# A change to a kernel

A Trainium2 kernel in Tile. Each change is traced through the code before it is run; then its result is given, and at the end why.

## The inputs

From the reference program:

~~~python
D_MODEL = 1024
BATCH = 1
SEQ = 2048
DEPTH = 1
CTX_LEN = 256
GRID_W = 64
ATT_HEADS = 8
ATT_KV_HEADS = 2
ATT_GROUP = ATT_HEADS // ATT_KV_HEADS
ATT_HEAD_DIM = 64
ATT_WIDTH = ATT_HEADS * ATT_HEAD_DIM
ATT_KV_WIDTH = ATT_KV_HEADS * ATT_HEAD_DIM
AXIS_DIM = ATT_HEAD_DIM // 2
ROPE_THETA = 10000.0
Q_BLOCK = 128
HG_HEADS = 4
HG_HEAD_DIM = 128
HG_WIDTH = HG_HEADS * HG_HEAD_DIM
MIX_WIDTH = ATT_WIDTH + HG_WIDTH
CHUNK = 64
D_FF = ((8 * D_MODEL // 3 + 255) // 256) * 256
EPS = 1e-6
IN_SIZES = (ATT_WIDTH, ATT_KV_WIDTH, ATT_KV_WIDTH, HG_WIDTH, HG_WIDTH, HG_WIDTH, HG_WIDTH, HG_WIDTH)
IN_COLS = sum(IN_SIZES)
IN_SPLIT_IDX = tuple(int(v) for v in np.cumsum(IN_SIZES)[:-1])
kernel_name = "hymba_gqa_hgrn2_prefix_dit_block"
_drawn_inputs = setup_inputs
def setup_inputs(seed: int = 0) -> dict:
    key = jax.random.key(seed)
    ks = jax.random.split(key, 17)
    nrm = lambda k, shape, s: jax.random.normal(k, shape, jnp.float32) * s
    return {
        "x": nrm(ks[0], (BATCH, SEQ, D_MODEL), 1.0),
        "c": nrm(ks[1], (BATCH, D_MODEL), 1.0),
        "ctx": nrm(ks[2], (BATCH, CTX_LEN, D_MODEL), 1.0),
        "c_ctx": nrm(ks[3], (D_MODEL,), 1.0),
        "w_mod": nrm(ks[4], (DEPTH, D_MODEL, 6 * D_MODEL), 0.5 * D_MODEL ** -0.5),
        "b_mod": nrm(ks[5], (DEPTH, 6 * D_MODEL), 0.02),
        "g_norm1": 1.0 + nrm(ks[6], (DEPTH, D_MODEL), 0.02),
        "w_in": nrm(ks[7], (DEPTH, D_MODEL, IN_COLS), D_MODEL ** -0.5),
        "g_q": 1.0 + nrm(ks[8], (DEPTH, ATT_HEAD_DIM), 0.02),
        "g_k": 1.0 + nrm(ks[9], (DEPTH, ATT_HEAD_DIM), 0.02),
        "lb_raw": nrm(ks[10], (DEPTH + 1, 2, HG_WIDTH), 0.5),
        "g_hg": 1.0 + nrm(ks[11], (DEPTH, HG_HEAD_DIM), 0.02),
        "w_out": nrm(ks[12], (DEPTH, MIX_WIDTH, D_MODEL), MIX_WIDTH ** -0.5),
        "g_norm2": 1.0 + nrm(ks[13], (DEPTH, D_MODEL), 0.02),
        "w_gu": nrm(ks[14], (DEPTH, D_MODEL, 2 * D_FF), D_MODEL ** -0.5),
        "w_down": nrm(ks[15], (DEPTH, D_FF, D_MODEL), D_FF ** -0.5),
        "g_final": 1.0 + nrm(ks[16], (D_MODEL,), 0.02),
    }
def setup_inputs(seed=0):
    import zlib
    import numpy as np
    out = dict(_drawn_inputs(seed))
    spreads = {}
    factors = {'ctx': 8.0,
     'c_ctx': 7.014,
     'g_norm1': 8.0,
     'g_q': 8.0,
     'g_k': 8.0,
     'lb_raw': 8.0,
     'g_hg': 8.0,
     'g_norm2': 8.0,
     'g_final': 2.861}
    for name, (base, spread) in spreads.items():
        noise = np.random.default_rng([zlib.crc32(name.encode()), seed]).standard_normal(out[name].shape)
        drawn = base * np.exp(spread * noise) if base else spread * noise
        out[name] = __import__('jax').numpy.asarray(drawn.astype(out[name].dtype))
    for name, factor in factors.items():
        out[name] = (out[name] * factor).astype(out[name].dtype)
    return out
~~~

## The kernel

This version passes the check below. Parts that the changes do not touch are left out, as marked.

~~~python
from contextlib import ExitStack
import numpy as np
import concourse.bass as bass
import concourse.tile as tile
from concourse import mybir
from concourse._compat import with_exitstack
F32 = mybir.dt.float32
F32R = mybir.dt.float32r
I32 = mybir.dt.int32
AF = mybir.ActivationFunctionType
ALU = mybir.AluOpType
AX = mybir.AxisListType
P = 128
D = 1024
KT = D // P
# ... lines 16 to 22 left out
NCH = T // P
# ... lines 24 to 27 left out
SP = 1
# ... lines 29 to 53 left out
def block_kernel(ctx: ExitStack, tc: tile.TileContext, a: dict, out: bass.AP, dbg=None):
# ... lines 55 to 57 left out
    def pool(stack, name, bufs=1, space=None, side=None):
        kw = dict(name=name, bufs=bufs, reuse_waits="tile", side=side)
        if space is not None:
            kw["space"] = space
        return stack.enter_context(tc.tile_pool(**kw))
# ... lines 63 to 80 left out
    NHF = NFF // 2
# ... lines 82 to 108 left out
        rw = sp.tile([P, 512], F32, tag=tag, name=f"rw_{name}", **({"bufs": QE} if tag == "qe" else {}))[:32, :P]
# ... lines 110 to 173 left out
    with ExitStack() as st:
# ... lines 175 to 189 left out
        def load_w(pieces):
            i = nchunk[0]
            nchunk[0] += 1
            ws = wst_p.tile([P, KT, 256], F32, tag="wst", name=f"ws{i}")
# ... lines 194 to 211 left out
        with ExitStack() as p1:
            ps_x = pool(p1, "ps_x", 4, PSUM)
            xh = pool(p1, "xh", 2)
            for gr in list(range(1, NTOK // 256)) + [0]:
                if gr == 0:
# ... lines 217 to 219 left out
                    xp2 = pool(p1, "xp3", 2, side="right")
# ... lines 221 to 224 left out
                for j in range(2):
# ... lines 226 to 234 left out
                    nc.vector.tensor_scalar(xt, xt, rs, None, op0=ALU.mult)
                    xs.append(xt)
                if gr == WL[0]:
                    first.append(load_w([(C_K, 256)]))
                if gr == WL[1]:
                    first.append(load_w([(C_HQ, 256)]))
                mo = 2 if gr == 0 else 0
                for kk in range(KT // 2):
                    pt = ps_x.tile([P, 512], F32, tag="t", name=f"xT{gr}_{kk}")
                    for i in range(2):
                        for j, xt in enumerate(xs):
# ... lines 246 to 249 left out
                    for i in range(2):
# ... lines 251 to 255 left out
                        else:
                            nc.vector.tensor_scalar(hh[:, cs], pt[:, cs], modc[:, mo, k:k + 1],
                                                    modc[:, mo + 1, k:k + 1], op0=ALU.mult, op1=ALU.add)
# ... lines 259 to 261 left out
                    (nc.vector if kk == 3 else nc.gpsimd).tensor_tensor(
                        hT[b][1][:, 2 * kk:2 * kk + 2, o:o + 256], hv, f32v(hi), op=ALU.subtract)
        evF = pool(st, "evF", 1, side="right")
        qp = pool(st, "qp", 1, side="right")
        ps_t = pool(st, "ps_t", 2, PSUM)
        ps_q = pool(st, "ps_q", 2, PSUM)
# ... lines 268 to 272 left out
        nc.vector.tensor_scalar(gqk[:, 0, :], gqk[:, 0, :], -ASCALE, None, op0=ALU.mult)
        def mod_chunk(j):
# ... lines 275 to 278 left out
            nc.vector.tensor_scalar(acc, wm[:, 0, :], sc[:, 0, 0:1], None, op0=ALU.mult)
            for k in range(1, KT):
                nc.vector.scalar_tensor_tensor(acc, wm[:, k, :], sc[:, k, 0:1], acc,
                                               op0=ALU.mult, op1=ALU.add)
# ... lines 283 to 289 left out
            nc.vector.tensor_tensor(row, row, pm[:1, :256], op=ALU.add)
            nc.sync.dma_start(modrow[:1, j * 256:(j + 1) * 256], row)
            yield
        def mm_cols(pm, w, b, c0):
            n = sizes[b]
            for k in range(KT):
                for i, (wi, hi) in enumerate(((0, 0), (0, 1), (1, 0))):
# ... lines 297 to 305 left out
        def both(e, pm):
            nc.scalar.activation(e, pm[:, 256:], AF.Copy)
            nc.vector.tensor_tensor(e, e, pm[:, :256], op=ALU.add)
# ... lines 309 to 319 left out
        def jobs_f(h, w):
            t0 = 0
            for b, n in enumerate(sizes):
                ft = evF.tile([P, 512, 2], F32, tag="ft", name=f"ft{h}{b}")
                for d in range(2):
# ... lines 325 to 328 left out
                    nc.vector.tensor_scalar(ft[:, :n, d], ft[:, :n, d], lbc[:, 1, dh:dh + 1],
                                            lbc[:, 0, dh:dh + 1], op0=ALU.mult, op1=ALU.add)
# ... lines 331 to 334 left out
        def tiles_of(ctx_too):
            t = 0
            for b, n in enumerate(sizes):
# ... lines 338 to 349 left out
        def jobs_g(c, w):
            for b, j, t in tiles_of(False):
# ... lines 352 to 357 left out
                nc.vector.tensor_tensor(e3, e3, ghg[:, None, :].to_broadcast([P, 2, P]), op=ALU.mult)
# ... lines 359 to 378 left out
        def qk_side(t, c):
# ... lines 380 to 385 left out
            raw = e[:, n:2 * n]
            src = s_qraw[c, lt * P:(lt + 1) * P, :] if isq else s_kraw[t * P:(t + 1) * P, :]
            nc.sync.dma_start(raw, src)
# ... lines 389 to 393 left out
            nc.scalar.activation(e[:, :n], raw, AF.Square)
            ss = sm.tile([P, 4], F32, tag="ss4", name=f"ss{name}")
            nc.vector.tensor_reduce(ss[:, :nh], hv(e[:, :n]), axis=AX.X, op=ALU.add)
# ... lines 397 to 399 left out
            nc.vector.tensor_tensor(x, hv(raw), rs[:, :, None].to_broadcast([P, nh, 64]), op=ALU.mult)
            nc.vector.tensor_tensor(x, x, gqk[:, 0 if isq else 1, None, :].to_broadcast([P, nh, 64]),
                                    op=ALU.mult)
            if lt is not None:
                y = hv(raw)
                y5 = raw.rearrange("p (h g s d) -> p h g s d", g=2, s=2, d=16)
                x5 = e[:, :n].rearrange("p (h g s d) -> p h g s d", g=2, s=2, d=16)
                sn = cs[:, 1, :].rearrange("p (g s d) -> p g s d", g=2, s=2)
                for g in range(2):
                    for s in range(2):
                        nc.vector.tensor_tensor(
                            y5[:, :, g, s, :], x5[:, :, g, 1 - s, :],
                            sn[:, g, s, :][:, None, :].to_broadcast([P, nh, 16]), op=ALU.mult)
                yield
                nc.gpsimd.tensor_tensor(x, x, cs[:, 0, None, :].to_broadcast([P, nh, 64]), op=ALU.mult)
                nc.vector.tensor_tensor(x, x, y, op=ALU.add)
            yield
            if isq:
                sk = qp.tile([P, 512], F32R, tag="sk", name=f"s{name}", bufs=SK)
                nc.scalar.activation(sk[:, n:], e[:, :n], AF.Copy)
                nc.vector.tensor_tensor(sk[:, :n], e[:, :n], f32v(sk[:, n:]), op=ALU.subtract)
# ... lines 421 to 432 left out
            else:
# ... lines 434 to 436 left out
                nc.vector.tensor_tensor(sk[:, :, 1, :], x, f32v(sk[:, :, 0, :]), op=ALU.subtract)
# ... lines 438 to 447 left out
        def first_maxima():
            early = w_pools[(len(steps) - 2) % 2].tile([P, 2, KT * 256], F32R, tag="wh", name="early")
            k0, kq = early[:, 0, :], early[:, 1, :]
            k1, qa = kq[:, :256], kq[:, 256:768]
            nc.sync.dma_start(f32v(k0), s_k[0][:, :2048])
# ... lines 453 to 458 left out
            for h in range(4):
                for k in range(4):
                    s = bank(h * 4 + k)
                    nc.tensor.matmul(s, qa[:, h * P:(h + 1) * P], k0[:, k * 512:(k + 1) * 512], start=True, stop=True)
# ... lines 463 to 481 left out
        side = []
# ... lines 483 to 485 left out
        def pump(n):
            if mqueue and next(mqueue[0], 0) == 0:
                mqueue.pop(0)
            since[0] += 1
            if side and len(active) < n and since[0] >= SP:
                active.append(side.pop(0))
                since[0] = 0
            for gen in list(active):
                if next(gen, 0) == 0:
# ... lines 495 to 504 left out
        for b in range(4):
            for gen, n in ((kv, 4 if b < 3 else 6), (hq, 2)):
                if b == 3 and gen is hq:
                    next(kv, 0)
                    w = load_w(steps[2][2])
                for _ in range(n):
                    next(gen)
        next(hq, 0)
        side += [qk_side(t, None) for t in range(NTOK // P)]
        order = ExitStack()
        order.enter_context(tc.manual_schedule(engines={mybir.EngineType.PE}))
        for i in range(2, len(steps)):
            f, c, _ = steps[i]
            wn = None
            if i in (3, 4):
                side += [qk_side(t + 2, c0) for t in range(NCH) for c0 in (i - 3,)]
# ... lines 521 to 523 left out
            if i == len(steps) - 2:
# ... lines 525 to 527 left out
                nc.vector.scalar_tensor_tensor(modc[:, 4, :], modc[:, 4, :], 1.0, gcol[:, 1, :],
                                               op0=ALU.add, op1=ALU.mult)
            if i == len(steps) - 1:
                early = first_maxima()
            for n, _ in enumerate(f(c, w)):
                if i == len(steps) - 1 and n > 2:
                    next(early, 0)
# ... lines 535 to 541 left out
        while side or active or mqueue:
            pump(PUMP)
        order.close()
    with ExitStack() as st:
        kvp = pool(st, "kvp", 1, side="right")
        qpl = pool(st, "qpl", 1, side="right")
        sm = pool(st, "sma", 3, side="right")
        pp = pool(st, "pp", 8, side="right")
        op = pool(st, "op", 1, side="right")
        ps_st = pool(st, "ps_st", 3, PSUM, side="right")
        ps_av = pool(st, "ps_av", 1, PSUM, side="right")
        hst = ctx.enter_context(ExitStack())
        hps = ctx.enter_context(ExitStack())
# ... lines 555 to 575 left out
        def later(d, f, *args):
            if d <= 0:
                f(*args)
            else:
                todo.setdefault(now[0] + d, []).append((f, args))
        class Unit:
# ... lines 582 to 604 left out
            def prepare(self):
# ... lines 606 to 613 left out
                if u:
# ... lines 615 to 617 left out
                    nc.gpsimd.tensor_tensor(self.kk, M, C, op=ALU.add)
                    for d in range(2):
                        getattr(nc, QI).tensor_tensor(self.Q[:, 1 - d, :], self.q, F[:, :, d], op=ALU.mult)
# ... lines 621 to 638 left out
            def level(self, pa=None):
# ... lines 640 to 659 left out
                def decayed():
                    nc.gpsimd.tensor_tensor(strided(M2[:], 0, odim), strided(M[:], 0, odim),
                                            strided(Tt[:], 2, [[8, g4], [3, 2], [0, hs]]), op=ALU.mult)
                def queries():
                    x = strided(self.Q[:], 0, [[2 * hs, nb // 2], [512 + hs, 2], [1, hs]])
                    nc.gpsimd.tensor_tensor(x, x, strided(Tt[:], 3, [[4, nb // 2], [-3, 2], [0, hs]]), op=ALU.mult)
                def crossed():
                    nc.gpsimd.tensor_tensor(strided(C[:], hs, idim), strided(M[:], hs, idim),
                                            strided(Tt[:], 1, [[8, g4], [5, 2], [0, hs]]), op=ALU.mult)
# ... lines 669 to 675 left out
            def extend(self, lv):
                while len(self.Ts) <= lv:
# ... lines 678 to 681 left out
                    nc.vector.tensor_reduce(T, self.Ts[l][:, :nb, :].rearrange("p (j s) d -> p j d s", s=2),
                                            axis=AX.X, op=ALU.mult)
                    self.Ts.append(T)
# ... lines 685 to 699 left out
            def forward(self, V, S):
                assert self.kt[0] is not None and S.setdefault('n', 0) == self.u
                S['n'] += 1
                order, S = S, S['t']
# ... lines 704 to 707 left out
                for c in range(self.nch):
                    later(STT[c], self.carry, c, ps, S, order)
            def carry(self, c, ps, S, order):
                if True:
                    g = self.t0 // P + c
                    assert order.setdefault('g', 0) == g
                    order['g'] += 1
                    if g == 0:
                        nc.vector.tensor_copy(S[:, 1, :], ps[:, :P])
                    else:
                        nc.vector.scalar_tensor_tensor(S[:, g + 1, :], S[:, g, :], self.T[:, c, 0:1],
                                                       ps[:, c * P:(c + 1) * P], op0=ALU.mult, op1=ALU.add)
# ... lines 720 to 725 left out
        class Readout:
# ... lines 727 to 734 left out
            def state(self, g, x, coef, add):
                t = self.states[g] = smh.tile([P, P], F32, tag="Sb", name=f"Sb{self.h}_{g}", bufs=8)
                nc.vector.scalar_tensor_tensor(t, x, coef, add, op0=ALU.mult, op1=ALU.add)
# ... lines 738 to 746 left out
            def output(self, u):
# ... lines 748 to 750 left out
                for c in range(3, -1, -1):
# ... lines 752 to 755 left out
                    nc.tensor.matmul(po[:, cs], Q[:, 0, cs], self.states.pop(g), start=False, stop=True)
# ... lines 757 to 769 left out
                later(GATE, nc.gpsimd.tensor_tensor, o3, o3, self.gt, ALU.mult)
                later(8, self.store, self.u, o, po, ss, self.gt)
            def scales(self, ss):
                ms = smh.tile([P, 4], F32, tag="ms", name=f"ms_o{self.h}{self.u}")
                nc.gpsimd.tensor_scalar(ms, ss, 1.0 / P, EPS / QSCALE ** 2, op0=ALU.mult, op1=ALU.add)
                rs = self.rs[id(ss)] = smh.tile([P, 4], F32, tag="rs", name=f"rs_o{self.h}{self.u}")
                nc.gpsimd.tensor_tensor(rs, ms, mhalf[:, :4], op=ALU.pow)
            def store(self, u, o, po, ss, gt):
                h, rs = self.h, self.rs.pop(id(ss))
# ... lines 779 to 782 left out
        class Recurrence:
            def __init__(self):
                self.lanes, self.made, self.ctx = {}, {}, {}
# ... lines 786 to 788 left out
                for h in range(NH):
# ... lines 790 to 797 left out
                    for i in range(4):
                        n = 4 * h + i
                        for d in range(2):
                            self.at(b + KEYS[i][d], self.close, n, d)
# ... lines 802 to 811 left out
                    for u, (c, o) in enumerate(zip(*((CHAIN, OUT) if h < NH - 1 else (CHAIN_LAST, OUT_LAST)))):
                        self.at(b + c, self.chain, h, u + 1)
                        self.at(b + o, self.output, h, u + 1)
            def at(self, x, f, *args):
                self.plan.setdefault(x, []).append((f, args))
            def prepare(self, n):
                self.made[n].prepare()
            def first_decay(self, n):
                self.made[n].extend(1)
            def diagonal(self, n):
                self.made[n].diagonal()
# ... lines 823 to 834 left out
            def close(self, n, d):
                self.made[n].keys(d)
# ... lines 837 to 841 left out
            def forward(self, n):
                self.made[n].forward(self.V[n // 4], self.S[n // 4])
            def readout(self, h):
                self.heads[h] = Readout(h, self.V[h], self.S[h],
                                        {u: self.made[4 * h + u - 1] for u in range(1, 5)}, self.ctx[h])
# ... lines 847 to 851 left out
            def begin(self, r):
                n = self.starts.get(r)
                if n is not None:
                    self.lanes[n % 2] = self.made[n]
                    if n % 4 == 0:
                        self.values(n // 4)
                n = self.starts.get(r + 1)
                if n is not None:
                    self.made[n] = Unit(n // 4, n % 4 + 1)
                    self.made[n].load()
            def decays(self, x):
                r = 2 * (x // NKT)
                for i in range(2):
                    for n, u in list(self.made.items()):
# ... lines 866 to 868 left out
            def step(self, x):
                for f, args in self.plan.pop(x, ()):
                    f(*args)
            def round(self):
# ... lines 873 to 879 left out
                parts = []
                for i, u in live:
                    parts.append(list(u.level(pa[:, i * 256:(i + 1) * 256])))
                    if u.lv == 7:
                        del self.lanes[i]
                for i in range(max(map(len, parts))):
                    for p in parts:
# ... lines 887 to 889 left out
        BATCHES = [[0, 8], [8, 18]]
        ROUNDS = [0, 1]
        EVENTS = [10, 20]
        class Item:
# ... lines 894 to 933 left out
            def scores(self, k):
# ... lines 935 to 945 left out
                if k % 2 and SUMS[p] in "PD":
                    later(ADD[SUMS[p]], self.add, p)
            def add(self, p):
# ... lines 949 to 953 left out
                (nc.gpsimd if SUMS[p] in "PQ" else nc.vector).tensor_tensor(t, a, self.pairs[p], op=ALU.add)
            def products(self, b):
                k0, k1 = BATCHES[b]
                if b == 0:
                    self.av = ps_av.tile([P, 512], F32, tag="av", name=f"av{self.nm}")
                for k in range(k0, k1):
# ... lines 960 to 965 left out
                for p in [p for p in range(k0 // 2, k1 // 2) if SUMS[p] == "."]:
# ... lines 967 to 978 left out
            def finish(self, ps, tag):
# ... lines 980 to 983 left out
                nc.vector.tensor_tensor(oo, self.ot[:, :256], pb[:, :256], op=ALU.mult)
# ... lines 985 to 1032 left out
        def load_wo(k, hf):
            hi, lo = wo[k][0][hf], wo[k][1][hf] = (wide or free).pop(0), free.pop(0)
            nc.sync.dma_start(f32v(lo), s_wo[k, :, hf * 512:(hf + 1) * 512])
        def split_wo(k, hf, eng, lag=0):
            hi, lo = wo[k][0][hf], wo[k][1][hf]
            nc.scalar.activation(hi, f32v(lo), AF.Copy)
            later(lag, eng.tensor_tensor, lo, f32v(lo), f32v(hi), ALU.subtract)
# ... lines 1040 to 1048 left out
        def split_mix(t, src, k0, k1, eng):
            mh, ml = mixed[t][1]
            pv = src.rearrange("p (k t) -> p k t", t=P)
            hv = mh[:, k0:k1, :]
            nc.scalar.activation(hv, pv, AF.Copy)
            eng.tensor_tensor(ml[:, k0:k1, :], pv, f32v(hv), op=ALU.subtract)
        def turn_heads(t, hs, eng, lag=0, ps=ps_h, tag="h"):
            pt = ps.tile([P, 512], F32, tag=tag, name=f"mt{t}_{hs[0]}")
            for i, h in enumerate(hs):
# ... lines 1058 to 1068 left out
        def y_part(t, hf, py, k):
            mh, ml = mixed[t][1]
            for i, (m, w) in enumerate(((mh, 0), (mh, 1), (ml, 0))):
                nc.tensor.matmul(py, m[:, k, :], wo[k][w][hf], start=(k == 0 and i == 0),
                                 stop=(k == KT - 1 and i == 2), skip_group_check=True)
        def y_ahead(k):
            for hf in range(2):
                if k == 0:
                    ahead[hf] = ps_mx.tile([P, 512], F32, tag="x", name=f"y{FIRST}_{hf}")
                y_part(FIRST, hf, ahead[hf], k)
        FIRST, KE, ahead = NCH // 2, 5, {}
# ... lines 1080 to 1084 left out
        for i in range(2 * KE):
            extra[X0].append((load_wo, (i // 2, i % 2)))
            extra.setdefault(X0 + 4 + 2 * i, []).append((split_wo, (i // 2, i % 2, WENG[i], LAGW)))
        extra[X0].insert(3, (load_att, (FIRST, f32v(KS[0][:, :D]))))
        extra[X0].insert(4, (load_heads, (FIRST, range(NH - 1))))
        extra.setdefault(X0 + 10, []).append((turn_first, ()))
        CHUNKS = [-10, -9, -8, -7, -6, -5, -4, -3, -2, -1, 0, 1, 2, 3, 4, 5, 6, 7]
        chunks, loads = {}, {}
        for n in range(1, NIT):
            for c in range(18):
                chunks.setdefault(NKT * (n - 1) + CHUNKS[c], []).append((n, c))
        rec = Recurrence()
        border = ExitStack()
        border.enter_context(tc.manual_schedule(engines={mybir.EngineType.SP, mybir.EngineType.PE, mybir.EngineType.DVE, mybir.EngineType.Activation, mybir.EngineType.Pool}))
# ... lines 1099 to 1105 left out
        rec.begin(0)
# ... lines 1107 to 1109 left out
        for x in range(CHUNKS[0], 0):
            for n, c in chunks.pop(x, ()):
                items[n].chunk(c)
        for x in range(NKT * NIT + 1):
# ... lines 1114 to 1116 left out
            if item is None:
                rec.begin(2 * NIT)
# ... lines 1119 to 1121 left out
                for k in range(KE, KT):
                    for hf in range(2):
                        load_wo(k, hf)
                    if k == KE:
                        gate1 = [f32v(free.pop(0)) for _ in range(2)]
                        for hf in range(2):
                            nc.sync.dma_start(gate1[hf], rows_bcast(modrow[0, 2 * D + hf * 512:2 * D + hf * 512 + 512]))
                for p in range(BATCHES[-1][0] // 2, BATCHES[-1][1] // 2):
                    if SUMS[p] in "EQ":
                        items[-1].add(p)
# ... lines 1132 to 1134 left out
                while todo:
                    for f, args in todo.pop(min(todo)):
# ... lines 1137 to 1152 left out
                border.close()
                hcs.close()
                xg = hp.tile([P, NTOK // P, P], F32, tag="V", name="x1", bufs=2).rearrange("p a b -> p (a b)")
# ... lines 1156 to 1163 left out
            if x == NKT:
                border.close()
                border.enter_context(tc.manual_schedule(engines={mybir.EngineType.PE, mybir.EngineType.DVE, mybir.EngineType.Activation, mybir.EngineType.Pool}))
# ... lines 1167 to 1178 left out
            for m, c in chunks.pop(x, ()):
                items[m].chunk(c)
            for f, args in todo.pop(x, []) + extra.pop(x, []):
                f(*args)
            if k == 6 and n:
                rec.begin(2 * n)
            if k == 12:
                rec.begin(2 * n + 1)
# ... lines 1187 to 1193 left out
            for e, t in enumerate(EVENTS):
                m, r = divmod(x - t, NKT)
                if r or m < 0:
                    continue
                made = rec.round() if e in ROUNDS else iter(())
                next(made, 0)
                for p in range(BATCHES[e][0] // 2, BATCHES[e][1] // 2):
                    if SUMS[p] in "EQ":
                        items[m].add(p)
                items[m].products(e)
                next(made, 0)
                for ahead, u in rec.decays(x) if e == TE else ():
                    u.extend(min(ahead, 7))
                if TE == 9 and e in ROUNDS:
                    for u in rec.lanes.values():
                        u.extend(u.lv)
    with ExitStack() as st:
        sm = pool(st, "smf", 4, side="right")
# ... lines 1212 to 1217 stand in the diff
        raw, V = {}, {}
        serial = [0]
        def slot(pl, dt=F32R):
            serial[0] += 1
            return pl.tile([P, 512], dt, tag="x", name=f"x{serial[0]}")
        def parts(name, src, eng, ph, pl):
            hi, lo = slot(ph), slot(pl)
            nc.scalar.activation(hi, src, AF.Copy)
            if eng is not None:
                eng.tensor_tensor(lo, src, f32v(hi), op=ALU.subtract)
            v = V.setdefault(name, ([], []))
            v[0].append(hi)
            v[1].append(lo)
            return lo
        def project_token(t):
            rw = slice(t * P, (t + 1) * P)
            xn = [t512(f"xn{t}{hf}") for hf in range(2)]
            x1 = [x1s[t % 2][:, hf * 512:(hf + 1) * 512] for hf in range(2)]
            last = (t + 1) % NCH == FIRST
            ss = sm.tile([P, 2], F32, tag="ss2", name=f"ss2_{t}")
            def square(hf, src, dst):
                nc.scalar.activation(dst, src, AF.Square, accum_out=ss[:, hf:hf + 1])
            def norm(src):
                s1 = sm.tile([P, 1], F32, tag="ss", name=f"ss1_{t}")
                nc.vector.tensor_tensor(s1, ss[:, 0:1], ss[:, 1:2], op=ALU.add)
# ... lines 1243 to 1249 stand in the diff
                norm(xn)
            for hf in range(2):
                nc.sync.dma_start(xn[hf], a["x"][0, rw, hf * 512:(hf + 1) * 512])
            for hf in range(2):
                py = ahead.pop(hf, None)
                if py is None:
# ... lines 1256 to 1263 stand in the diff
                    load_mix((t + 1) % NCH)
                    turn_mix((t + 1) % NCH)
            mixed.pop(t)
            if last:
                homes["norm"] = norm_last
            else:
                nc.sync.dma_start(s_x1[rw, :], x1s[t % 2])
                norm(x1)
            return xn
        def normed_block(blk, xns):
            tb = blk % 2
            for k in range(KT):
                pt = (ps1 if blk == 1 else ps0).tile([P, 512], F32, tag="b", name=f"nt{blk}_{k}")
                for j in range(4):
                    o = k % 4 * P
                    nc.tensor.transpose(pt[:, j * P:(j + 1) * P], xns[j][k // 4][:, o:o + P], ident)
                r, kr = divmod(k, KT // 2)
                x = (ol.tile([P, 512], F32, tag="o", name=f"h2{k}", bufs=2) if blk == 0 else
                     slot(vA if blk >= 2 else homes["x"], F32))
                if blk == 1:
                    nc.scalar.activation(x, pt, AF.Identity, scale=modc[:, 4, k:k + 1], bias=modc[:, 5, k:k + 1])
                else:
                    nc.vector.tensor_scalar(x, pt, modc[:, 4, k:k + 1], modc[:, 5, k:k + 1],
                                            op0=ALU.mult, op1=ALU.add)
                if blk < 2:
                    nc.sync.dma_start(s_h2[blk][:, k, :], x)
                else:
                    raw[r, tb, kr] = x
                if blk == 2:
                    parts(("B11", "B21")[r], x, nc.vector if k % 2 else nc.gpsimd, vA, vA)
                if k % 2:
                    yield
        def early_sums():
            for (r, tb), (r0, tb0), (r1, tb1) in (((0, 0), (0, 1), (0, 0)), ((0, 1), (1, 1), (0, 1))):
# ... lines 1298 to 1303 stand in the diff
                    return
        homes = {}
        before = iter(())
        early = iter(())
        for blk in (2, 3, 0, 1):
            xns = []
# ... lines 1310 to 1316 stand in the diff
                    next(before, 0)
                else:
# ... lines 1319 to 1329 stand in the diff
            def diff(x, y):
                t = t512(f"d{serial[0]}_{len(V)}")
                nc.vector.tensor_tensor(t, x, y, op=ALU.subtract)
                return t
            def made(n, x, ph, pl):
                lo = parts(n, x, None, ph, pl)
                if pair == 0:
                    yield 0
                nc.vector.tensor_tensor(lo, x, f32v(V[n][0][-1]), op=ALU.subtract)
            if pair == 0:
                V.clear()
                for tb in range(2):
                    for k in range(KT):
                        raw[k // KH, tb, k % KH] = slot(vA, F32)
                for k in range(KT):
                    nc.sync.dma_start(raw[k // KH, 0, k % KH], s_h2[0][:, k, :])
                    yield 0
                for k in range(KT):
                    nc.sync.dma_start(raw[k // KH, 1, k % KH], s_h2[1][:, k, :])
                    yield from made(("B11", "B21")[k // KH], raw[k // KH, 0, k % KH], vA, vA)
# ... lines 1350 to 1361 stand in the diff
            yield 1
            for k in range(KH):
# ... lines 1364 to 1374 stand in the diff
            yield 1
        order = [j + half * NHF for j in range(NHF) for half in range(2)]
        fetched = {}
        def fetch(pair, ff):
            gu = fetched[pair, ff] = [wraw.tile([P, KT, P], F32, tag=f"w{ab}", name=f"w{pair}_{ff}{ab}")
                                      for ab in range(2)]
            for ab, w in enumerate(gu):
                c0 = ab * DFF + ff * P
                nc.sync.dma_start(w, a["w_gu"][0, :, c0:c0 + P].rearrange("(k p) c -> p k c", p=P))
        ENG = mybir.EngineType
        fixed = ExitStack()
        def fix(*engines):
            fixed.close()
            if engines:
                fixed.enter_context(tc.manual_schedule(engines=set(engines)))
        def hidden(pair, side, made, tail):
            with ExitStack() as d1:
                wva = pool(d1, "wva", 4)
                wsum = pool(d1, "wsum", 4)
                wvb = pool(d1, "wvb", 12)
                if pair:
                    homes["x"] = pool(d1, "hx", 3)
# ... lines 1397 to 1403 stand in the diff
                    out = {}
                    def parts(n, src, eng):
                        hi, lo = (wva.tile([P, H, P], F32R, tag=f"v{ff % 2}", name=f"{n}{x}{nm}") if n in ("A11", "A12") else
                                  wvb.tile([P, H, P], F32R, tag="v", name=f"{n}{x}{nm}") for x in "hl")
                        nc.scalar.activation(hi, src, AF.Copy)
                        eng.tensor_tensor(lo, src, f32v(hi), op=ALU.subtract)
                        out[n] = hi, lo
                    def total(n, x, y, op):
                        t = wsum.tile([P, H, P], F32, tag="s", name=f"{n}{nm}")
                        slow.tensor_tensor(t, x, y, op=op)
                        return t
                    parts("A11", a11, nc.vector)
                    parts("A12", a12, nc.vector)
                    yield out
                    s1 = total("S1", a21, a22, ALU.add)
                    parts("S1", s1, slow)
                    yield out
                    s2 = total("S2", s1, a11, ALU.subtract)
                    parts("S2", s2, nc.vector)
                    yield out
                    s4 = total("S4", a12, s2, ALU.subtract)
                    parts("S4", s4, nc.vector)
                    yield out
                    s3 = total("S3", a11, a21, ALU.subtract)
                    parts("S3", s3, slow)
                    yield out
                    parts("A22", a22, slow)
                    yield out
                def product(acc, w, x, start, stop):
                    for k in range(KH):
                        for i, (wi, xi) in enumerate(((0, 0), (0, 1), (1, 0))):
                            nc.tensor.matmul(acc, w[wi][:, k, :], x[xi][k],
                                             start=(start and k == 0 and i == 0),
                                             stop=(stop and k == KH - 1 and i == 2),
                                             skip_group_check=True)
                begun = {}
                def begin(ff):
                    if (pair, ff) not in fetched:
                        fetch(pair, ff)
                    begun[ff] = weights(ff)
                    begun[ff] = begun[ff], next(begun[ff])
                def first(ff):
                    if ff not in begun:
                        begin(ff)
                    ws, W = begun.pop(ff)
                    A = bank(f"pA{pair}_{ff}", ps0)
                    product(A, W["A11"], V["B11"], True, False)
                    r0 = t512(f"r0{pair}_{ff}")
                    nc.scalar.activation(r0, A, AF.Copy)
                    return ws, W, A, r0
                def second(ff, W, r0):
                    C = bank(f"pC{pair}_{ff}", ps1)
                    product(C, W["A12"], V["B21"], True, True)
                    nc.vector.tensor_tensor(r0, C, r0, op=ALU.add)
                    nc.scalar.activation(r0, r0, AF.Silu)
                def store(n, j, t):
                    nc.sync.dma_start(s_hid[pair][n][j], t)
                if pair:
                    with tc.high_priority():
                        for ff in order[:2]:
                            fetch(pair, ff)
                        begin(order[0])
# ... lines 1466 to 1477 stand in the diff
                    next(before)
                h = {}
                for n, ff in enumerate(order):
                    half, j = divmod(ff, NHF)
                    nm = f"{pair}_{ff}"
                    ws, W, A, r0 = ahead.pop(0)
                    B = bank(f"pB{nm}", ps1)
                    if n == 2 and not pair:
                        fix()
                    if n == NFF - 1:
                        fix(ENG.SP, ENG.PE)
                    if n == NFF - 1:
                        tail()
                    if n:
                        for _ in ws:
# ... lines 1493 to 1518 stand in the diff
                    if n + 1 < NFF and not ahead:
                        ahead.append(first(order[n + 1]))
                    for _ in ws:
# ... lines 1522 to 1529 stand in the diff
                        store("A22", j, r1)
                        (a11, a21), (a12, a22) = h[0], h[1]
                        s3, s2, s4 = (t512(f"s{i}{nm}") for i in "324")
                        nc.gpsimd.tensor_tensor(s3, a11, a21, op=ALU.subtract)
                        store("S3", j, s3)
                        nc.gpsimd.tensor_tensor(a21, a21, a22, op=ALU.add)
                        store("S1", j, a21)
                        nc.gpsimd.tensor_tensor(s2, a21, a11, op=ALU.subtract)
                        store("S2", j, s2)
                        nc.gpsimd.tensor_tensor(s4, a12, s2, op=ALU.subtract)
                        store("S4", j, s4)
                        h = {}
                    if not pair or n > 2:
                        next(side, 0)
                    if n > 2 and n % 5 == 0:
                        next(side, 0)
        quadrant = lambda r, c, j: a["w_down"][0, (r * NHF + j) * P:(r * NHF + j + 1) * P, c * 512:(c + 1) * 512]
        def right_sums():
            for j in range(NHF):
# ... lines 1549 to 1556 left out
                nc.vector.tensor_tensor(b[0, 0], b[0, 1], b[0, 0], op=ALU.subtract)
                nc.sync.dma_start(s_wt["T1"][j], b[0, 0])
                nc.vector.tensor_tensor(b[0, 1], b[1, 1], b[0, 1], op=ALU.subtract)
                nc.sync.dma_start(s_wt["T3"][j], b[0, 1])
                nc.vector.tensor_tensor(b[1, 1], b[1, 1], b[0, 0], op=ALU.subtract)
                nc.sync.dma_start(s_wt["T2"][j], b[1, 1])
                nc.vector.tensor_tensor(b[1, 0], b[1, 0], b[1, 1], op=ALU.subtract)
                nc.sync.dma_start(s_wt["T4"][j], b[1, 0])
                yield
        AHEAD = 5
        plan = [("A11", "B11", "A", True, False, (0, 0)), ("S1", "T1", "B", True, False, (1, 1)),
                ("S2", "T2", "A", False, False, (0, 1)), ("S4", "B22", "B", False, True, (0, 1)),
                ("S3", "T3", "A", False, False, (1, 1)), ("A12", "B21", "C", True, True, (0, 0)),
                ("A22", "T4", "A", False, True, (1, 0))]
# ... lines 1571 to 1582 left out
        def advance(side, n):
            for whole in side:
# ... lines 1585 to 1587 left out
        def down(pair, side, tail):
            with ExitStack() as d2:
# ... lines 1590 to 1597 left out
                def high(i, f):
# ... lines 1599 to 1601 left out
                    hi = slot(vA) if pair == 0 else dw.tile([P, 512], F32R, tag="p", name=f"dh{i}{f}")
                    nc.scalar.activation(hi, f32v(lo), AF.Copy)
                    ready.setdefault(i, []).append((hi, lo))
                def low(i, f):
# ... lines 1606 to 1608 left out
                    nc.vector.tensor_tensor(lo, f32v(lo), f32v(hi), op=ALU.subtract)
# ... lines 1610 to 1620 left out
                def norm(tb, t):
                    s1 = sm.tile([P, 1], F32, tag="ss", name=f"ss1f{pair}{tb}{t}")
                    nc.vector.tensor_tensor(s1, sss[tb, t][:, 0:1], sss[tb, t][:, 1:2], op=ALU.add)
                    return rstd_from(sm, s1, D, 1, f"xf{pair}{tb}{t}")
                def emptied(n, acc, t):
                    tb, cb = plan[n][5]
                    last = n == len(plan) - 1
# ... lines 1628 to 1630 left out
                    nc.vector.tensor_tensor(x, acc, gate2[:, cs], op=ALU.mult)
                    (nc.vector if last or pair else nc.gpsimd).tensor_tensor(y[:, cs], y[:, cs], x, op=ALU.add)
# ... lines 1633 to 1636 left out
                    if n == 4 or n == 5:
                        later.append((n, t))
                    if last:
                        square(1, 0, t)
                        rs = norm(1, t)
                        nc.vector.scalar_tensor_tensor(y[:, :512], y[:, :512], rs, gfin[:, :512],
                                                       op0=ALU.mult, op1=ALU.mult)
                        nc.scalar.activation(y[:, 512:], y[:, 512:], AF.Copy, scale=rs)
                        nc.sync.dma_start(out[0, row(1, t), :], y)
                def finished(n, t):
                    if n == 4:
                        y = ys[1, t][:, 512:]
                        nc.vector.tensor_tensor(y, y, gfin[:, 512:], op=ALU.mult)
                    else:
                        y = ys[0, t]
                        rs = norm(0, t)
                        nc.vector.scalar_tensor_tensor(y, y, rs, gfin, op0=ALU.mult, op1=ALU.mult)
                        nc.sync.dma_start(out[0, row(0, t), :], y)
                def mms(i, t):
# ... lines 1656 to 1658 left out
                    for f, (l, r) in enumerate(((lh, rh), (lh, rl), (ll, rh))):
# ... lines 1660 to 1670 left out
                for i, (n, j) in enumerate(steps):
# ... lines 1672 to 1677 left out
                    if i == 0 and pair:
                        fix(ENG.SP, ENG.DVE, ENG.Activation, ENG.PE)
                    if i == len(steps) - 6:
                        fix(*([ENG.SP] if pair else []))
# ... lines 1682 to 1693 left out
                    if 5 <= i < 13 or i > 14 and not pending and not later:
                        advance(side, 1 + (i % 3 == 0 and i > 13))
# ... lines 1696 to 1699 left out
                    if pending:
                        emptied(*pending.pop(0))
                    elif later:
                        finished(*later.pop(0))
# ... lines 1704 to 1713 left out
        def loads_hidden():
            for ff in order[:2]:
                fetch(0, ff)
# ... lines 1717 to 1740 left out
def kernel(**inputs):
    import concourse.bacc as _bacc
    from concourse.bass_utils import run_bass_kernel_spmd as _run
# ... lines 1744 to 1751 left out
    outs = [nc.dram_tensor(f"out_{i}_dram", s, mybir.dt.from_np(np.dtype(d)), kind="ExternalOutput").ap()
            for i, (s, d) in enumerate(_OUTS)]
# ... lines 1754 to 1757 left out
~~~

## The check

Each version is built for the chip and then run in the instruction-level simulator with its race detector on. The run must end, and the outputs must be finite and agree with the reference within bounds. A version can fail by a data race, a semaphore race, a deadlock, NaN or inf, wrong values, a read of memory that it has not written, or a refusal by the build. The simulator fills memory that was never written with NaN and refuses most reads of bytes that still belong to an earlier tile. Tile gives a tile its slot at its first write; tiles of one tag take their slots in the order in which the code first writes them, while other ready work may be reordered; a deadlock over slots is found when the kernel is built.

## Change 1, to the kernel above

~~~diff
--- before.py
+++ after.py
@@ -1212,6 +1212,7 @@
         pool(st, "padf", side="right").tile([P, 32], F32, name="padf")
         vA = pool(st, "vA", 8 * KT // 2, side="right")
         tmp = pool(st, "tmp", 10, side="right")
+        vT = pool(st, "vT", 4, side="right")
         ps0 = pool(st, "ps0", 4, PSUM, "right")
         t512 = lambda n: tmp.tile([P, 512], F32, tag="x", name=n)
         KH = KT // 2
@@ -1243,7 +1244,11 @@
                 rs = rstd_from(sm, s1, D, 1, f"x2_{t}")
                 for hf in range(2):
                     nc.vector.tensor_scalar(xn[hf], src[hf], rs, None, op0=ALU.mult)
+            def empty(hf, py):
+                nc.vector.tensor_tensor(x1[hf], py, gate1[hf], op=ALU.mult)
+                nc.vector.tensor_tensor(xn[hf] if last else x1[hf], x1[hf], xn[hf], op=ALU.add)
             def norm_last():
+                empty(1, py)
                 for hf in range(2):
                     nc.sync.dma_start(s_x1[rw, hf * 512:(hf + 1) * 512], xn[hf])
                     square(hf, xn[hf], slot(homes["x"], F32))
@@ -1256,8 +1261,8 @@
                     py = ps_mx.tile([P, 512], F32, tag="x", name=f"y{t}_{hf}")
                     for k in range(KT):
                         y_part(t, hf, py, k)
-                nc.vector.tensor_tensor(x1[hf], py, gate1[hf], op=ALU.mult)
-                nc.vector.tensor_tensor(xn[hf] if last else x1[hf], x1[hf], xn[hf], op=ALU.add)
+                if not last or hf == 0:
+                    empty(hf, py)
                 if not last:
                     square(hf, x1[hf], xn[hf])
                 if hf == 0 and t != FIRST and not last:
@@ -1298,6 +1303,13 @@
                 for k in range(KH):
                     nc.vector.tensor_tensor(raw[r, tb, k], raw[r0, tb0, k], raw[r1, tb1, k], op=ALU.subtract)
                     yield k == KH - 1
+        def early_parts():
+            yield from early_sums()
+            for k in range(2):
+                parts("T1", raw[0, 0, k], nc.vector, vT, vT)
+            for k in range(2):
+                nc.vector.tensor_tensor(raw[0, 0, k], raw[1, 1, k], raw[0, 0, k], op=ALU.subtract)
+            yield True
         def phase(gen):
             for whole in gen:
                 if whole:
@@ -1310,7 +1322,8 @@
             for j in range(4):
                 if blk * 4 + j == FIRST - 1:
                     turn = ctx.enter_context(ExitStack())
-                    turn.enter_context(tc.manual_schedule(engines={mybir.EngineType.SP, mybir.EngineType.Activation}))
+                    turn.enter_context(tc.manual_schedule(engines={mybir.EngineType.SP, mybir.EngineType.Activation, mybir.EngineType.DVE,
+                                                                 mybir.EngineType.PE, mybir.EngineType.Pool}))
                 xns.append(project_token(blk * 4 + j))
                 if j < 2:
                     next(before, 0)
@@ -1319,11 +1332,11 @@
                     phase(early)
             before = normed_block(blk, xns)
             if blk == 3:
-                early = early_sums()
+                early = early_parts()
         hps.close()
         hst.close()
         wraw = pool(st, "wraw", 2, side="right")
-        vB = pool(st, "vB", 6 * KH, side="right")
+        vB = pool(st, "vB", 6 * KH - 4, side="right")
         ps1 = pool(st, "ps1", 4, PSUM, "right")
         bank = lambda n, p: p.tile([P, 512], F32, tag="b", name=n)
         def build(pair):
@@ -1350,12 +1363,13 @@
                 for _ in early_sums():
                     yield 0
             T1 = [raw.pop((0, 0, k)) for k in range(KH)]
-            for t in T1:
-                yield from made("T1", t, vB, vB)
+            k0 = 2 if pair else 0
+            for k, t in enumerate(T1[k0:]):
+                yield from made("T1", t, *[vT if k0 + k < 2 else vB] * 2)
             yield 1
             T2 = T1
-            for k, t in enumerate(T1):
-                nc.vector.tensor_tensor(t, raw[1, 1, k], t, op=ALU.subtract)
+            for k, t in enumerate(T1[k0:]):
+                nc.vector.tensor_tensor(t, raw[1, 1, k0 + k], t, op=ALU.subtract)
                 yield 0
             for t in T2:
                 yield from made("T2", t, vB, vB)
@@ -1364,11 +1378,16 @@
                 yield from made("B22", raw.pop((1, 1, k)), vB, vB)
             yield 1
             T4 = []
+            if pair:
+                for k in range(KH):
+                    yield from made("T3", raw.pop((0, 1, k)), vA, vA)
+                yield 1
             for k in range(KH):
                 T4.append(diff(raw.pop((1, 0, k)), T2.pop(0)))
                 yield 0
-            for k in range(KH):
-                yield from made("T3", raw.pop((0, 1, k)), vA, vA)
+            if not pair:
+                for k in range(KH):
+                    yield from made("T3", raw.pop((0, 1, k)), vA, vA)
             yield 1
             for t in T4:
                 yield from made("T4", t, vA, vA)
@@ -1397,7 +1416,7 @@
                     homes["h"] = pool(d1, "hr")
                 def weights(ff):
                     nm = f"{pair}_{ff}"
-                    slow = nc.vector if pair and ff == 0 else nc.gpsimd
+                    slow = nc.vector if pair and ff in order[:2] else nc.gpsimd
                     g, u = fetched.pop((pair, ff))
                     H = KT // 2
                     a11, a12, a21, a22 = g[:, :H], g[:, H:], u[:, :H], u[:, H:]
@@ -1466,12 +1485,13 @@
                     homes.pop("norm")()
                     with tc.high_priority():
                         begin(order[1])
-                    turn.close()
-                    fix(ENG.PE)
                 ahead = []
                 with tc.high_priority():
                     for ff in order[:2]:
                         ahead.append(first(ff))
+                        if pair:
+                            next(ahead[0][0])
+                            phase(made)
                         second(ff, *ahead[-1][1::2])
                 if pair:
                     next(before)
@@ -1493,26 +1513,41 @@
                             pass
                     if n > 1:
                         second(ff, W, r0)
-                    phase(made)
-                    next(ws, 0)
+                    opening = pair and n == 0
+                    if not opening:
+                        phase(made)
+                        next(ws, 0)
                     product(B, W["S1"], V["T1"], True, False)
                     r4 = t512(f"r4{nm}")
+                    if opening:
+                        phase(made)
+                        next(ws)
                     nc.scalar.activation(r4, B, AF.Copy)
                     next(before, 0)
-                    phase(made)
-                    next(ws, 0)
+                    if not opening:
+                        phase(made)
+                        next(ws, 0)
                     product(A, W["S2"], V["T2"], False, False)
                     r1 = t512(f"r1{nm}") if n or not pair else homes["h"].tile([P, 512], F32, name=f"r1{nm}")
                     nc.scalar.activation(r1, A, AF.Copy)
-                    phase(made)
-                    next(ws, 0)
+                    if opening:
+                        next(ws)
+                        phase(made)
+                        next(ws)
+                    else:
+                        phase(made)
+                        next(ws, 0)
                     product(B, W["S4"], V["B22"], False, True)
                     next(before, 0)
                     nc.vector.tensor_tensor(r1, B, r1, op=ALU.add)
                     nc.scalar.activation(r1, r1, AF.Silu)
+                    if opening:
+                        begin(order[2])
                     phase(made)
                     next(ws, 0)
                     product(A, W["S3"], V["T3"], False, False)
+                    if opening:
+                        phase(made)
                     nc.vector.tensor_tensor(r4, A, r4, op=ALU.add)
                     nc.gpsimd.tensor_tensor(r1, r1, r4, op=ALU.mult)
                     phase(made)
@@ -1522,8 +1557,8 @@
                         pass
                     product(A, W["A22"], V["T4"], False, True)
                     nc.vector.tensor_tensor(r0, A, r0, op=ALU.mult)
-                    if n == 0 and pair:
-                        fix()
+                    if opening:
+                        turn.close()
                     h[half] = r0, r1
                     store(("A11", "A12")[half], j, r0)
                     if half:
~~~

### Trace

1. The diff, in order.
   - A pool `vT` of 4 slots is added. `empty(hf, py)` is factored out of `project_token`, and on the last token the `hf == 1` evacuation moves into `norm_last`.
   - `early_parts` makes `T1` parts for k = 0, 1 in `vT` and turns those raw tiles into `T2`.
   - `turn` now fixes SP, Activation, DVE, PE and Pool. `vB` shrinks from 24 to 20 slots.
   - `build` starts `T1` and the `T2` subtraction at `k0`. For pair 1 it makes `T3` (in `vA`) before the `T4` differences, where they came first.
   - `slow` is the Vector engine for two columns. `hidden` reorders `phase(made)` and `next(ws)` in the opening trip, calls `begin(order[2])` early, and closes `turn` at the end of that trip.

2. Is `early_parts` run on raw tiles that exist? After block 3, `before` is its `normed_block` with four yields, and j = 0, 1 of block 0 take two `next(before, 0)` each. All of block 3's raw tiles are therefore issued before the first `phase(early)` at j = 2. Calls fall at j = 2, 3 of blocks 0 and 1, four against three phases. The values agree: `raw[0,0]` becomes B12 − B11 = T1, and later B22 − T1 = T2. This closes.

3. Does `V["T1"]` hold four entries in order? `early_parts` appends k = 0, 1, then `build(1)` appends k = 2, 3 through `T1[k0:]`. The `T2` loop starts at 2, while `for t in T2` covers all four. The list order is right.

4. Do `vT` and `vB` suffice? Pair 1 puts 2 × 2 = 4 tiles in `vT`. It puts 4 (`T1`), 8 (`T2`) and 8 (`B22`) in `vB`, 20 against `6 * KH - 4` = 20. Pair 0 counts the same, in the same order. They fit.

5. Does each product in the opening trip find its operands?
   - The two passes of `first` give S1 with phase 1 (`T1`), then S2 with phase 2 (`T2`).
   - With n = 0, `product(B, W["S1"], V["T1"])` runs, then phase 3 (`B22`) and S4. The S2 product follows, then S3, phase 4 (`T3`) and A22.
   - After the S4 product come `begin(order[2])`, phase 5 (`T4` differences), the S3 product and phase 6 (`T4` parts).

   Every name is made before use. For `begin(order[2])`, `order` is 0, 11, 1, 12, so columns 11 and 1 share tag `v1`. Column 11's A11 and A12 were last read in `first` and `second`, already issued. No name is missing.

6. Does moving `T3` ahead of the `T4` differences fit in `vA`? The pool has `8 * KT // 2` = 32 slots under one tag.
   - Block 2 takes 8 raw tiles (`raw[r,0,k]`) and, from `parts(("B11", "B21")[r], x, ..., vA, vA)`, 16 hi and lo tiles. Block 3 takes 8 raw tiles (`raw[r,1,k]`). The total is 32, so the pool is full.
   - The 16 tiles of B11 and B21 are read by `product(A, W["A11"], V["B11"], ...)` and `product(C, W["A12"], V["B21"], ...)` for every column of the pair. They do not come free in the opening trip.
   - Phase 3 reads `raw[1,1,k]` for the last time, so four slots come free.
   - `raw[0,0,k]` now holds T2 and is read again by `diff(raw.pop((1, 0, k)), T2.pop(0))`. `raw[1,0,k]` is read there too. These eight stay occupied until phase 5. Popping a dictionary entry frees nothing while a later instruction reads the tile.

7. Phase 4 by hand, each k taking two `vA` slots and releasing one, `raw[0,1,k]`, only after the lo subtraction has read it.
   - k = 0: 4 free, 2 taken, 1 released, 3 free.
   - k = 1: 2 taken, 1 released, 2 free.
   - k = 2: 2 taken, none left, 1 released, 1 free.
   - k = 3: hi takes the last one. Occupied are 16 (B11, B21), 4 (`raw[0,0]`), 4 (`raw[1,0]`), 6 (T3 for k = 0..2), `raw[0,1,3]` and hi: 32. The lo tile needs a 33rd.

   The slot that could come next is `raw[0,1,3]`, but its final reader is the very instruction that writes lo: `nc.vector.tensor_tensor(lo, x, f32v(V[n][0][-1]), op=ALU.subtract)`.

8. Can a `T4` difference run earlier and free a slot? It is a Vector instruction writing a `tmp` tile, traced in phase 5. `turn` has DVE under `manual_schedule`, and `turn.close()` comes only after the A22 product. The Vector order is therefore fixed as traced: the lo subtraction stands ahead of every `diff`, and the queue is strict FIFO, as the Trainium skill's page on PSUM says in "Engine vs sequencer instructions". The wait cannot be met.

9. Would the earlier order have met this? There the differences released `raw[1,0]` and `raw[0,0]`, eight slots, before any T3 tile. With the four of `raw[1,1]`, 12 were free against 8 needed. Pair 0 keeps that order. The count agrees with the base passing, and only pair 1 overflows.

10. What of `empty(1, py)` in `norm_last`? It runs after `hps.close()` and `hst.close()` and reads `py`, `gate1` and `x1`. The pools behind the last two are in left-out lines, as is what a close does to later readers, so this stays a possible hazard and not a finding. Operand legality holds: `empty` reads one PSUM input on the Vector engine.

11. The certain fault is the 33rd `vA` tile in phase 4 of pair 1. It follows from counts alone, and the fixed Vector order removes the only escape. A cycle over slots is found at build, ahead of any run. The closed-pool reads are second and uncertain. The forecast is a deadlock over slots.

Verdict before the run: it deadlocks (chance of passing: 9 in 100).

### Result

The version deadlocked.

~~~text
DeadlockException: Deadlock detected!
Tile x72_19943 (needed by I-19945, InstTensorTensor from kernel.py::1351) is waiting for a slot of tag 'x' of pool 'vA' (bufs=32); all of that tag's slots are held by x10_18528, x11_18530, x12_18531, x13_18627, x14_18629, x15_18630, x16_18638, x17_18640, x18_18641, x19_18649, x1_18495, x20_18651, x21_18652, x22_18660, x23_18662, x24_18663, x28_18956, x2_18497, x3_18498, x4_18506, x5_18508, x65_19930, x66_19931, x67_19934, x68_19935, x69_19938, x6_18509, x70_19939, x71_19942, x7_18517, x8_18519, x9_18520.
Tile w1_11_19981 (needed by I-19983, InstDMACopy from kernel.py::1402) is waiting for a slot of tag 'w1' of pool 'wraw' (bufs=2); all of that tag's slots are held by w1_01_19688, w1_111_19692.
Tile w1_20_20412 (needed by I-20414, InstDMACopy from kernel.py::1402) is waiting for a slot of tag 'w0' of pool 'wraw' (bufs=2); all of that tag's slots are held by w1_10_19980, w1_120_20271.
If the tiles on a line above must be live at the same time, raise bufs= for their tag or give some of them another tag.
  line 1789, in kernel: with tile.TileContext(nc, schedule_with_timeline_sim=True) as tc:
~~~

## Trying a fix

Steps 6 to 8 hold: `x72` is the lo tile of T3 for k = 3, and the 32 names on the `vA` line are its full pool. The `w1_11` and `w1_20` fetch waits are likely consequences. One difference before T3 supplies two slots.

~~~diff
--- before.py
+++ after.py
@@ -1380,8 +1380,9 @@
             T4 = []
             if pair:
+                T4.append(diff(raw.pop((1, 0, 0)), T2.pop(0)))
                 for k in range(KH):
                     yield from made("T3", raw.pop((0, 1, k)), vA, vA)
                 yield 1
-            for k in range(KH):
+            for k in range(len(T4), KH - 1 if pair else KH):
                 T4.append(diff(raw.pop((1, 0, k)), T2.pop(0)))
                 yield 0
@@ -1392,4 +1393,6 @@
             for t in T4:
                 yield from made("T4", t, vA, vA)
+                if len(T4) < KH:
+                    T4.append(diff(raw.pop((1, 0, len(T4))), T2.pop(0)))
             yield 1
         order = [j + half * NHF for j in range(NHF) for half in range(2)]
~~~

T3 starts with 6 free `vA` slots and ends with 2. In `tmp`, four `xn` tiles, two `r0` and `r4` leave 3 of 10 slots, so a fourth difference in phase 5 would block the fixed Vector queue. It now follows the first T4 parts, which release a slot. T4 then fills `vA` to exactly 32. Pair 0 is unchanged. Left-out lines, the late `empty(1, py)` and faults after the opening trip remain the risk. Chance of passing: 76 in 100.

The patched version passed the check.

The run confirms the cause and the patch, which was not run on a chip. It cures the fault for the check by moving one difference before `T3`, which gives up a little of `T3`'s lead. No run tested the second hunk alone. The forecast's "would block the fixed Vector queue" does not hold: its `tmp` count passes over the two `next(before, 0)` calls of the opening trip, which trace the rest of block 1's transposes ahead of phase 5, so the four `xn` tiles are not held there. `vA` alone needs no such delay.

## Why change 1 failed

The rule comes from the code's counts and the message: a new tile of a full tag cannot count on a slot whose last reader is the instruction that writes the tile, or stands behind it in a fixed engine order. Before change 1 all four differences came before `T3`, which left 12 slots free for 8 tiles, and `turn` did not fix the Vector engine's order.

On a chip. The build stops while the instructions are being ordered, so no program exists and nothing reaches a chip.

The trace in hindsight. The forecast was right. Steps 6 and 7 decided it, with step 8 closing the escape through an earlier difference, and they hold. Step 10 rested on left-out lines about the closed pools. Its possible hazard, `empty(1, py)` in `norm_last`, stands unchanged in the patched version, so the check did not object to it there; this settles nothing beyond the check.

To carry over. When a change moves tile-making steps ahead of the instructions that last read other tiles of the same tag, recount the free slots step by step. Count a slot whose last reader is the instruction that writes the new tile, or a later one in a fixed engine order, as still held.
